# Gate building: column staging moved from the Vector to the Scalar engine, one-hot operations fused, and low-part cuts of weight tiles done in pairs

A Trainium2 kernel in raw Bass, reviewed for correctness before it was run.

## The reference

~~~python
import jax, jax.numpy as jnp
from jax import lax
import numpy as np
D_MODEL = 1024
BATCH = 1
SEQ = 512
DEPTH = 1
CHUNK = 64
MIX_WIDTH = D_MODEL
POOL_WIDTH = MIX_WIDTH // 2
POOL_WINDOWS = (2, 4, 8, 16)
POOL_GROUPS = len(POOL_WINDOWS)
POOL_GROUP_DIM = POOL_WIDTH // POOL_GROUPS
ATTN_WIDTH = MIX_WIDTH - POOL_WIDTH
HEAD_DIM = 64
N_Q_HEADS = ATTN_WIDTH // HEAD_DIM
N_KV_HEADS = 2
GQA_GROUP = N_Q_HEADS // N_KV_HEADS
KV_WIDTH = N_KV_HEADS * HEAD_DIM
WINDOW = 128
WINDOW_CHUNKS = max(1, int(round(WINDOW / CHUNK)))
IN_WIDTH = POOL_WIDTH + ATTN_WIDTH + 2 * KV_WIDTH
PEER_HEADS = 8
PEER_NKEYS = 128
PEER_EXPERTS = PEER_NKEYS * PEER_NKEYS
PEER_TOPK = 16
PEER_QDIM = 256
PEER_HALF = PEER_QDIM // 2
PEER_TOKEN_BLOCK = 128
PLE_DIM = 256
LN_EPS = 1e-5
DEEPNORM_ALPHA = (2.0 * DEPTH) ** 0.25
DEEPNORM_BETA = (8.0 * DEPTH) ** -0.25
kernel_name = "hybrid_pool_swa_peer_deepnorm"
def _layer_norm(x, g, b):
    xf = x.astype(jnp.float32)
    mu = jnp.mean(xf, axis=-1, keepdims=True)
    var = jnp.mean(jnp.square(xf - mu), axis=-1, keepdims=True)
    y = (xf - mu) * lax.rsqrt(var + LN_EPS)
    return (y * g.astype(jnp.float32) + b.astype(jnp.float32)).astype(x.dtype)
def _alibi_slopes(n):
    return np.array([2.0 ** (-8.0 * (h + 1) / n) for h in range(n)], dtype=np.float32)
def _pool_mixer(u, w_groups, scale):
    B, S, _ = u.shape
    ug = u.reshape(B, S, POOL_GROUPS, POOL_GROUP_DIM).astype(jnp.float32)
    cs = jnp.cumsum(ug, axis=1)
    pos1 = jnp.arange(1, S + 1).astype(jnp.float32)[None, :, None]
    outs = []
    for gi, w in enumerate(POOL_WINDOWS):
        c = cs[:, :, gi]
        lag = jnp.pad(c, ((0, 0), (w, 0), (0, 0)))[:, :S]
        cnt = jnp.minimum(pos1, float(w))
        outs.append((c - lag) / cnt - ug[:, :, gi])
    d = jnp.stack(outs, axis=2).astype(u.dtype)
    y = jnp.einsum('bsgc,gcd->bsgd', d, w_groups)
    return y.reshape(B, S, POOL_WIDTH) * scale
def _window_attention(q, k, v, sinks):
    B, S, _ = q.shape
    nc = S // CHUNK
    W = WINDOW_CHUNKS
    L = W * CHUNK
    qc = q.reshape(B, nc, CHUNK, N_KV_HEADS, GQA_GROUP, HEAD_DIM)
    def band(t):
        tc = t.reshape(B, nc, CHUNK, N_KV_HEADS, HEAD_DIM)
        tp = jnp.pad(tc, ((0, 0), (W - 1, 0), (0, 0), (0, 0), (0, 0)))
        return jnp.concatenate([tp[:, j:j + nc] for j in range(W)], axis=2)
    kb, vb = band(k), band(v)
    s = jnp.einsum('bcqkgd,bcskd->bckgqs', qc, kb).astype(jnp.float32) * (HEAD_DIM ** -0.5)
    q_pos = np.arange(CHUNK)[:, None]
    k_off = np.arange(L)[None, :] - (W - 1) * CHUNK
    dist = np.abs(q_pos - k_off).astype(np.float32)
    slopes = _alibi_slopes(N_Q_HEADS).reshape(N_KV_HEADS, GQA_GROUP)
    bias = jnp.asarray(-slopes[:, :, None, None] * dist[None, None])
    valid = (np.arange(nc)[:, None] - (W - 1) + np.arange(L)[None, :] // CHUNK) >= 0
    s = s + bias[None, None]
    s = jnp.where(jnp.asarray(valid)[None, :, None, None, None, :], s, -1e30)
    sink = sinks.astype(jnp.float32).reshape(N_KV_HEADS, GQA_GROUP)[None, None, :, :, None, None]
    m = jnp.maximum(jnp.max(s, axis=-1, keepdims=True), sink)
    e = jnp.exp(s - m)
    pr = e / (jnp.sum(e, axis=-1, keepdims=True) + jnp.exp(sink - m))
    o = jnp.einsum('bckgqs,bcskd->bcqkgd', pr.astype(v.dtype), vb)
    return o.reshape(B, S, ATTN_WIDTH)
def _peer(h, wq, subkeys, u_tab, v_tab):
    B, S, D = h.shape
    T = B * S
    K = PEER_TOPK
    xt = h.reshape(T, D)
    q = (xt @ wq).reshape(T, PEER_HEADS, 2, PEER_HALF).astype(jnp.float32)
    s = jnp.einsum('thpd,hpnd->thpn', q, subkeys.astype(jnp.float32))
    sv, si = lax.top_k(s, K)
    comb = (sv[:, :, 0, :, None] + sv[:, :, 1, None, :]).reshape(T, PEER_HEADS, K * K)
    cs, ci = lax.top_k(comb, K)
    ia = jnp.take_along_axis(si[:, :, 0], ci // K, axis=-1)
    ib = jnp.take_along_axis(si[:, :, 1], ci % K, axis=-1)
    idx = ia * PEER_NKEYS + ib
    g = jax.nn.softmax(cs, axis=-1).astype(h.dtype)
    nb = T // PEER_TOKEN_BLOCK
    def block(args):
        xb, eb, gb = args
        a = jnp.einsum('td,thkd->thk', xb, u_tab[eb])
        w = gb * jax.nn.gelu(a, approximate=False)
        return jnp.einsum('thk,thkd->td', w, v_tab[eb])
    out = lax.map(block, (xt.reshape(nb, PEER_TOKEN_BLOCK, D),
                          idx.reshape(nb, PEER_TOKEN_BLOCK, PEER_HEADS, K),
                          g.reshape(nb, PEER_TOKEN_BLOCK, PEER_HEADS, K)))
    return out.reshape(B, S, D)
def setup_inputs(seed: int = 0) -> dict:
    key = jax.random.key(seed)
    ks = jax.random.split(key, 24)
    f32 = jnp.float32
    D = D_MODEL
    nrm = lambda k, shape, sc: jax.random.normal(k, shape, f32) * sc
    return {
        "x": nrm(ks[0], (BATCH, SEQ, D), 1.0),
        "p": nrm(ks[1], (DEPTH, BATCH, SEQ, PLE_DIM), 1.0),
        "ln_in_g": 1.0 + nrm(ks[2], (D,), 0.02),
        "ln_in_b": nrm(ks[3], (D,), 0.02),
        "w_in": nrm(ks[4], (DEPTH, D, IN_WIDTH), D ** -0.5),
        "pool_w": nrm(ks[5], (DEPTH, POOL_GROUPS, POOL_GROUP_DIM, POOL_GROUP_DIM), POOL_GROUP_DIM ** -0.5),
        "pool_scale": 1.0 + nrm(ks[6], (DEPTH, POOL_WIDTH), 0.02),
        "attn_sinks": nrm(ks[7], (DEPTH, N_Q_HEADS), 0.5),
        "w_o": nrm(ks[8], (DEPTH, MIX_WIDTH, D), MIX_WIDTH ** -0.5 * DEEPNORM_BETA),
        "ln1_g": 1.0 + nrm(ks[9], (DEPTH, D), 0.02),
        "ln1_b": nrm(ks[10], (DEPTH, D), 0.02),
        "peer_wq": nrm(ks[11], (DEPTH, D, PEER_HEADS * PEER_QDIM), D ** -0.5),
        "peer_subkeys": nrm(ks[12], (DEPTH, PEER_HEADS, 2, PEER_NKEYS, PEER_HALF), PEER_HALF ** -0.5),
        "peer_u": nrm(ks[13], (DEPTH, PEER_EXPERTS, D), D ** -0.5),
        "peer_v": nrm(ks[14], (DEPTH, PEER_EXPERTS, D), DEEPNORM_BETA),
        "ple_w": nrm(ks[15], (DEPTH, PLE_DIM, D), PLE_DIM ** -0.5 * DEEPNORM_BETA),
        "ple_gate_w": nrm(ks[16], (DEPTH, D, D), D ** -0.5),
        "ple_gate_b": nrm(ks[17], (DEPTH, D), 0.01),
        "ln2_g": 1.0 + nrm(ks[18], (DEPTH, D), 0.02),
        "ln2_b": nrm(ks[19], (DEPTH, D), 0.02),
    }
def reference(x, p, ln_in_g, ln_in_b, w_in, pool_w, pool_scale, attn_sinks, w_o,
              ln1_g, ln1_b, peer_wq, peer_subkeys, peer_u, peer_v,
              ple_w, ple_gate_w, ple_gate_b, ln2_g, ln2_b):
    h = _layer_norm(x, ln_in_g, ln_in_b)
    s_q = POOL_WIDTH
    s_k = s_q + ATTN_WIDTH
    s_v = s_k + KV_WIDTH
    for i in range(DEPTH):
        z = h @ w_in[i]
        y_pool = _pool_mixer(z[..., :s_q], pool_w[i], pool_scale[i])
        y_attn = _window_attention(z[..., s_q:s_k], z[..., s_k:s_v], z[..., s_v:], attn_sinks[i])
        mix = jnp.concatenate([y_pool, y_attn], axis=-1) @ w_o[i]
        h = _layer_norm(DEEPNORM_ALPHA * h + mix, ln1_g[i], ln1_b[i])
        ffn = _peer(h, peer_wq[i], peer_subkeys[i], peer_u[i], peer_v[i])
        gate = jax.nn.sigmoid(h @ ple_gate_w[i] + ple_gate_b[i])
        ple = gate * (p[i] @ ple_w[i])
        h = _layer_norm(DEEPNORM_ALPHA * h + ffn + ple, ln2_g[i], ln2_b[i])
    return h
_drawn_inputs = setup_inputs
def setup_inputs(seed=0):
    import zlib
    import numpy as np
    out = dict(_drawn_inputs(seed))
    spreads = {}
    factors = {'pool_scale': 2.742,
     'attn_sinks': 18.644,
     'ple_gate_b': 57.938,
     'ln2_g': 8.472,
     'ln2_b': 8.285}
    for name, (base, spread) in spreads.items():
        noise = np.random.default_rng([zlib.crc32(name.encode()), seed]).standard_normal(out[name].shape)
        drawn = base * np.exp(spread * noise) if base else spread * noise
        out[name] = __import__('jax').numpy.asarray(drawn.astype(out[name].dtype))
    for name, factor in factors.items():
        out[name] = (out[name] * factor).astype(out[name].dtype)
    return out
~~~

## The kernel before

This version passed the check below.

Parts that the change does not touch are left out, as marked.

~~~python
from contextlib import ExitStack
import numpy as np
import concourse.bass as bass
from concourse import mybir
F32 = mybir.dt.float32
F16 = mybir.dt.float16
U32 = mybir.dt.uint32
ALU = mybir.AluOpType
ACT = mybir.ActivationFunctionType
AX = mybir.AxisListType
P = 128
D = 1024
T = 512
TT = T // P
ND = TT - 1
TD = ND * P
KD = D // P
HALF = 512
CHUNK = 64
HD = 64
NCH = T // CHUNK
PAIRS = 4
GROUPS = 4
WINDOWS = (2, 4, 8, 16)
PAD = 16
HEADS = 8
K = 16
NKEY = 128
N_IN, N_O, N_Q, N_G, N_U = 10, 8, 16, 8, 128
COLUMNS = ("k", "v", "q0", "q1", "u0", "q2", "u1", "q3", "u2", "u3")
IN_SBUF = {name: i + 1 for i, name in enumerate(COLUMNS)}
T_IN = 0
T_O = T_IN + N_IN
T_Q = T_O + N_O
T_G = T_Q + N_Q
T_U = T_G + N_G
AREA = 21500
RING = 4
SPLIT_AHEAD = 2
LOAD_AHEAD = 6
S_ACT = 16.0
S_W = 256.0
S_V = 16.0
S_G = 64.0
ALPHA = 2.0 ** 0.25
EPS = 1e-5
NEG = -1e30
LOWEST = -3.0e38
U_TOPK = 24
U_SOFTMAX = 8
U_GATES = TD // 8
U_KEPT = 8
POOL_FIRST, POOL_TILES = T_Q + SPLIT_AHEAD, N_Q + N_G + U_TOPK + U_SOFTMAX
U_EARLY = U_TOPK + U_SOFTMAX + U_GATES + U_KEPT
N_BOTH = N_U - U_EARLY
T_BOTH = T_U + U_EARLY
T_LATE = T_BOTH + 2 * N_BOTH
N_LATE = U_EARLY
T_ALL = T_LATE + N_LATE
STORED = (N_LATE - U_KEPT) // 4
EIGHTS = N_BOTH // 8
TOK = 32
GCH = TD // TOK
WIDE, NARROW = 4, 4
N_CAND = WIDE * K + (K - WIDE) * NARROW
HK = HEADS * K
ROW_RING = 8
KEPT_DOTS = 8
EIGHT_DOTS = (24, 24, 24)
EIGHT_SUMS = (24, 24)
assert U_GATES + KEPT_DOTS + sum(EIGHT_DOTS) == HK and sum(EIGHT_SUMS) + N_LATE - 8 == HK
assert len(EIGHT_DOTS) + len(EIGHT_SUMS) == EIGHTS and N_LATE % 8 == 0
BATCH = 16
VG = 4
FINAL_ORDER = (ND, *range(ND))
POOL_ADDS = ((), (0, 1, 2))
# ... lines 77 to 94 left out
class Tally:
    def __init__(self, eng, sem):
        self.eng, self.sem, self.count, self.turns = eng, sem, 0, 0
    def mark(self, instruction):
        instruction.then_inc(self.sem, 1)
        self.count += 1
    def settle(self):
        self.eng.wait_ge(self.sem, self.turns + self.count)
    def link(self, instruction):
        self.mark(instruction)
        self.settle()
def at_least(eng, sem, value):
    if isinstance(value, int) and value <= 0:
        return
    eng.wait_ge(sem, value)
def layer(nc, tiles, u_rows, v_rows, x, ple_in, ple_w, norms, gate_b, small, pool_w, subkeys, alibi, ident, iota_oh, iota_k,
          out):
    gelu_dram = nc.dram_tensor("gelu_scratch", [STORED, P, VG, TD], F32, kind="Internal").ap()
    gates_dram = nc.dram_tensor("gates_scratch", [GCH, P, P, TOK], F32, kind="Internal").ap()
    with ExitStack() as ctx:
        def sb(name, shape, dt=F32):
            return ctx.enter_context(nc.sbuf_tensor(name, shape, dt))
        def sem(name):
            return ctx.enter_context(nc.semaphore(name))
        bank = ctx.enter_context(nc.psum_tensor("bank", [P, 8, HALF], F32))
# ... lines 120 to 143 left out
        taken = [0]
        def part(shape, dt=F32):
            size = int(np.prod(shape)) * (2 if dt == F16 else 4) // 4
            a = area[:, taken[0]:taken[0] + size]
# ... lines 148 to 204 left out
        onehot = ple_gate[:, :, :].rearrange("p a b -> p (a b)").bitcast(F16).rearrange(
            "p (s t n) -> p s t n", s=4, t=BATCH)
        sparse_sum = ple_gate[:, 2 * ND:, :].rearrange("p a n -> p (a n)")
        expert_rows = [*(ple_sb[:, 2 * s:2 * s + 2, :].rearrange("p a n -> p (a n)") for s in range(4)),
                       *(norm_rows[:, s, :] for s in range(2)),
                       *(area[:, AREA - (s + 1) * D:AREA - s * D] for s in range(2))]
        assert taken[0] <= AREA - 2 * D
        expert_f = sb("expert_f", [P, HK])
        expert_id = sb("expert_id", [P, HK], U32)
        dots_now = sb("dots_now", [P, 24])
        dots = sb("dots", [P, HK])
        sparse_w = sb("sparse_w", [P, HK])
        sparse_w_now = sb("sparse_w_now", [P, 24])
        taken[0] = 0
        gate_chunk = part([2, P, TOK])
        onehot_hi = part([2, BATCH, NKEY], F16)
        onehot_lo = part([2, BATCH, NKEY], F16)
        gelu_kept = part([U_KEPT, TD])
        assert taken[0] <= picks_at
        taken[0] = 0
        gelu_in = part([2, VG, TD])
        gates_in = part([2, GCH, VG, TOK])
        weight = part([RING, TD])
        weight_cut = part([RING, 2, TD], F16)
        ident_in, small_in, consts_in, tables_in, ple_loaded, subkeys_in, norms_in = (sem(n) for n in (
            "ident_in", "small_in", "consts_in", "tables_in", "ple_loaded", "subkeys_in", "norms_in"))
        x_in = [sem(f"x_in{t}") for t in range(TT)]
        tile_in = [sem(f"tile_in{s}") for s in range(RING)]
        hi_cut, lo_cut, tile_used = sem("hi_cut"), sem("lo_cut"), sem("tile_used")
        raw_scaled = sem("raw_scaled")
        columns_out = sem("columns_out")
        stats_done, rstd_done, norm_done = sem("stats_done"), sem("rstd_done"), sem("norm_done")
# ... lines 237 to 243 left out
            "probs_turned", "probs_T_done", "pv_done", "o_hi", "o_lo"))
        pool_d_done, pool_prod, pool_own, scale_done, y_hi, y_lo = (sem(n) for n in (
            "pool_d_done", "pool_prod", "pool_own", "scale_done", "y_hi", "y_lo"))
        mix_done, resid_done = sem("mix_done"), sem("resid_done")
        scores_done, scores_out = sem("scores_done"), sem("scores_out")
        ple_prod, ple_out, gate_prod, gate_lin, gate_biased, gate_sig, gated, ple_added = (sem(n) for n in (
            "ple_prod", "ple_out", "gate_prod", "gate_lin", "gate_biased", "gate_sig", "gated", "ple_added"))
        rows_in = [sem(f"rows_in{s}") for s in range(ROW_RING)]
        ids_done, rows_used, dots_done, dots_gelu = (sem(n) for n in (
            "ids_done", "rows_used", "dots_done", "dots_gelu"))
        picks_done, gate_shift, gate_exp, gates_done = (sem(n) for n in (
            "picks_done", "gate_shift", "gate_exp", "gates_done"))
        rows_turned, rows_idx, rows_hi, rows_done = (sem(n) for n in (
            "rows_turned", "rows_idx", "rows_hi", "rows_done"))
        onehot_done, gates_prod, gates_out = sem("onehot_done"), sem("gates_prod"), sem("gates_out")
        gelu_stored = [sem(f"gelu_stored{s}") for s in range(VG)]
        gates_stored = [sem(f"gates_stored{s}") for s in range(2)]
        gates_loaded = [sem(f"gates_loaded{s}") for s in range(2)]
        gelu_loaded = [sem(f"gelu_loaded{s}") for s in range(2)]
        weight_done, weight_hi, weight_lo = sem("weight_done"), sem("weight_hi"), sem("weight_lo")
        experts_done, final_sum, final_done, stored = (sem(n) for n in (
            "experts_done", "final_sum", "final_done", "stored"))
        final_scaled, pool_final = sem("final_scaled"), sem("pool_final")
        dve_own = sem("dve_own")
        block = ctx.enter_context(nc.Block())
        @block.sync
        def _(sp):
            def load(t):
                at_least(sp, lo_cut, t.plus(1 - RING).n)
                src = tiles[t.n] if isinstance(t.n, int) else tiles[bass.ds(t.n, 1)].rearrange("a p n -> (a p) n")
                sp.dma_start(raw[:, t.slot, :], src).then_inc(tile_in[t.slot], 16)
            def store_gelu(group, slot, expert):
                sp.wait_ge(columns_out, N_IN + N_Q + 1 + expert)
                dst = gelu_dram[group, :, slot, :] if isinstance(group, int) else \
                    gelu_dram[bass.ds(group, 1), :, slot, :].rearrange("a p t -> (a p) t")
                sp.dma_start(dst, gelu_out[:, slot, :]).then_inc(gelu_stored[slot], 16)
            def load_gates(group, first, parity):
                at_least(sp, weight_done, VG * (group - 1))
# ... lines 282 to 303 left out
            sp.dma_start(ple_w_sb, ple_w).then_inc(ple_loaded, 16)
            sp.dma_start(iota_oh_sb[:], iota_oh).then_inc(tables_in, 16)
            sp.dma_start(iota_k_sb[:], iota_k).then_inc(tables_in, 16)
            sp.dma_start(gate_b_row[:], gate_b.partition_broadcast(P)).then_inc(tables_in, 16)
# ... lines 308 to 325 left out
            def store_gates(chunk, s, target):
                sp.wait_ge(gates_out, target)
                dst = gates_dram[chunk] if isinstance(chunk, int) else \
                    gates_dram[bass.ds(chunk, 1)].rearrange("a p n t -> (a p) n t")
                sp.dma_start(dst, gate_chunk[:, s]).then_inc(gates_stored[s], 16)
            def build_gates(it):
                for s in range(2):
                    for j in range(4):
# ... lines 334 to 465 left out
        def _(pe):
# ... lines 467 to 569 left out
            def pool_product(g, turned_m):
# ... lines 571 to 573 left out
                nc.tensor.matmul(bank[:, 2 + g % 2, :], pool_w_sb[:, g, :], pool_d[:, g, :],
                                 start=True, stop=True).then_inc(pool_prod, 1)
            pe.wait_ge(ident_in, 16)
            turn_columns()
# ... lines 578 to 619 left out
            def first_mix(t):
                pe.wait_ge(lo_cut, t.n + 1)
                pe.wait_ge(o_lo, 1)
                free = {0: (s_out, 8), 1: (y_lo, GROUPS), 2: (columns_out, N_IN), 3: (o_lo, PAIRS)}
                for tt in (0, 2, 1, 3):
                    pe.wait_ge(*free[tt])
                    for step, (a, b) in enumerate(((0, 0), (0, 1), (1, 0))):
                        for h in range(2):
                            mm = nc.tensor.matmul(bank[:, 2 * tt + h, :], mixT[:, a, 0, tt * P:(tt + 1) * P],
                                                  cut[:, t.slot, b, h * HALF:(h + 1) * HALF],
                                                  start=(step == 0), stop=False)
                mm.then_inc(tile_used, 1)
            first_mix(Tile(T_O))
            for k in range(1, KD - RING):
# ... lines 634 to 648 left out
            def key_scores(hp, j, index):
                pe.wait_ge(columns_out, index + 1)
                at_least(pe, scores_out, hp - 1)
                for t in range(TT):
                    last = nc.tensor.matmul(bank[:, 6 + j % 2, t * P:(t + 1) * P],
# ... lines 654 to 656 left out
                                            start=True, stop=True, skip_group_check=True)
                last.then_inc(scores_done, 1)
            def retrieve(it):
                for j in range(4):
# ... lines 661 to 678 left out
                columns(Tile(T_U + U_TOPK + j), u_index + U_TOPK + j, j % 2, TD, 6)
            pe.wait_ge(gates_done, 1)
            for w in range(3):
                for t in range(ND):
                    last = nc.tensor.transpose(bank[:, w, t * P:(t + 1) * P], picked[:, w, t, :], ident_sb[:])
                last.then_inc(rows_turned, 1)
            pe.wait_ge(rows_idx, 2)
            pe.wait_ge(rows_done, 1)
            def gate_products(q, b):
                pe.wait_ge(onehot_done, q + 1)
                for four in range(4):
                    at_least(pe, gates_out, 4 * q + four - 3)
                    for u in range(4):
                        t = 4 * four + u
                        dst = bank[:, four, u * P:(u + 1) * P]
                        nc.tensor.matmul(dst, onehot[:, b, t, :], onehot_hi[:, b, t, :],
                                         start=True, stop=False, skip_group_check=True)
                        mm = nc.tensor.matmul(dst, onehot[:, b, t, :], onehot_lo[:, b, t, :],
                                              start=False, stop=True, skip_group_check=True)
                    mm.then_inc(gates_prod, 1)
            def build_gates(it):
                for s in range(2):
                    for j in range(4):
                        c = U_TOPK + U_SOFTMAX + 4 * s + j
                        columns(Tile(T_U + c, 8, it), u_index + c + 8 * it, j % 2, TD, 6)
                        if j % 2:
                            gate_products(4 * it + 2 * s + j // 2, j // 2)
            build_gates(0)
            with pe.Fori(1, U_GATES // 8) as it:
                build_gates(it)
            for c in range(U_EARLY - U_KEPT, U_EARLY):
                columns(Tile(T_U + c), u_index + c, c % 2, TD, 6)
            u_index += U_EARLY
# ... lines 712 to 742 left out
            for h in range(2):
                for i, t in enumerate(last):
                    for step, (a, b) in enumerate(((0, 0), (0, 1), (1, 0))):
                        mm = nc.tensor.matmul(bank[:, 2 * (ND - 1) + h, :],
                                              weight_cut[:, i, a, (ND - 1) * P:ND * P],
                                              cut[:, t.slot, b, h * HALF:(h + 1) * HALF],
                                              start=False, stop=(i == RING - 1 and step == 2))
                mm.then_inc(experts_done, 1)
        @block.scalar
        def _(act):
            def split_hi(t):
                act.wait_ge(tile_in[t.slot], 16 * (t.round + 1))
                at_least(act, tile_used, t.n - RING + 1)
                nc.scalar.activation(cut[:, t.slot, 0, :], raw[:, t.slot, :], ACT.Copy,
                                     scale=t.scale).then_inc(hi_cut, 1)
            def scale_and_split_hi(t):
                act.wait_ge(tile_in[t.slot], 16 * (t.round + 1))
                nc.scalar.activation(raw[:, t.slot, :], raw[:, t.slot, :], ACT.Copy,
                                     scale=S_W).then_inc(raw_scaled, 1)
                act.wait_ge(raw_scaled, t.n - POOL_FIRST + 1)
                act.wait_ge(tile_used, t.n - RING + 1)
                nc.scalar.activation(cut[:, t.slot, 0, :], raw[:, t.slot, :], ACT.Copy).then_inc(hi_cut, 1)
            def take_ple(first):
                for b in (first, first + 1):
                    act.wait_ge(ple_prod, b + 1)
                    nc.scalar.activation(ple_sb[:, b, :], bank[:, 4 + b % 2, :], ACT.Copy).then_inc(ple_out, 1)
            def turn_hi(stage, mine=range(2 * TT)):
                for i in mine:
                    t, kh = i // 2, i % 2
                    act.wait_ge(turned, KD * stage + i + 1)
                    nc.scalar.activation(hT[:, 0, 4 * kh:4 * kh + 4, t * P:(t + 1) * P],
                                         bank[:, turn_bank(stage, i), :].rearrange("p (k t) -> p k t", k=4), ACT.Copy,
                                         scale=S_ACT).then_inc(turned_hi, 1)
            def take(n, dst):
                act.wait_ge(tile_used, n + 1)
                nc.scalar.activation(dst, bank[:, 4 + n % 2, :], ACT.Copy,
                                     scale=1 / (S_W * S_ACT)).then_inc(columns_out, 1)
            def exponentials(m):
                act.wait_ge(max_done, m + 1)
# ... lines 782 to 787 left out
            def take_probs_T(m):
                act.wait_ge(probs_turned, m + 1)
                at_least(act, pv_done, m - 1)
                nc.scalar.activation(probs_T[:, m % 2, :], bank[:, 2 + m % 2, :], ACT.Copy).then_inc(probs_T_done, 1)
            def take_o(j):
                act.wait_ge(pv_done, 2 * j + 2)
                nc.scalar.activation(mixT[:, 0, j, :], bank[:, 6 + j % 2, :], ACT.Copy,
                                     scale=S_ACT).then_inc(o_hi, 1)
            def roots(stage, i=None):
                order = norm_order(stage)
# ... lines 798 to 800 left out
                act.wait_ge(stats_done, n + 1)
                nc.scalar.activation(std[:, cols], variance[:, cols], ACT.Sqrt).then_inc(rstd_done, 1)
                act.wait_ge(shift_done, n + 1)
                for m in mine if stage else range(2):
                    t = order[m]
                    nc.scalar.activation(hn[:, t, :], hn[:, t, :], ACT.Identity, bias=shift[:, t:t + 1],
                                         scale=rstd[:, t:t + 1]).then_inc(centred, 1)
            def take_y(g):
                act.wait_ge(pool_prod, g + 1)
                act.wait_ge(scale_done, 1)
                nc.scalar.activation(mixT[:, 0, PAIRS + g, :], bank[:, 2 + g % 2, :], ACT.Copy,
                                     scale=pool_scale_s[:, g:g + 1]).then_inc(y_hi, 1)
            def gain(k):
                act.wait_ge(turned, k + 1)
                nc.scalar.activation(x_turned[:, k, :], bank[:, turn_bank(0, k), :], ACT.Identity,
                                     bias=gain_cols[:, 1, k:k + 1],
                                     scale=gain_cols[:, 0, k:k + 1]).then_inc(gained_by_act, 1)
            def gained_hi(k):
                act.wait_ge(gained_by_act if k % 2 else gained_by_dve, k // 2 + 1)
# ... lines 820 to 845 left out
            for c in range(2):
                nc.scalar.activation(v_band[:, 4 * c:4 * c + 4, :],
                                     bank[:, 6 + c, :].rearrange("p (a b) -> p a b", a=4),
                                     ACT.Copy).then_inc(v_band_done, 1)
            split_hi(Tile(5))
            exponentials(0)
# ... lines 852 to 903 left out
            def take_scores(hp, j):
                act.wait_ge(scores_done, hp + 1)
                dst = scores[:, hp, :] if isinstance(hp, int) else \
                    scores[:, bass.ds(hp, 1), :].rearrange("p a n -> p (a n)")
                nc.scalar.activation(dst, bank[:, 6 + j % 2, :], ACT.Copy).then_inc(scores_out, 1)
            def retrieve(it):
                for j in range(4):
                    t = Tile(T_Q + j, 4, it)
                    scale_and_split_hi(t.plus(SPLIT_AHEAD))
                    act.wait_ge(tile_used, t.n + 1)
                    at_least(act, scores_done, 4 * it + j - 1)
                    nc.scalar.activation(queries[:, j % 2, :], bank[:, 4 + j % 2, :], ACT.Copy,
                                         scale=1 / (S_W * S_ACT)).then_inc(columns_out, 1)
                    if j:
                        take_scores(4 * it + j - 1, j - 1)
# ... lines 919 to 924 left out
            for b in range(8):
                if b < 6:
                    act.wait_ge(gate_prod, b // 2 + 1)
                else:
                    act.wait_ge(tile_used, T_U)
                nc.scalar.activation(ple_gate[:, b, :], bank[:, b, :], ACT.Copy,
                                     scale=1 / (S_W * S_ACT)).then_inc(gate_lin, 1)
            def gelu(t, slot, group=None, used=None, kept=None):
                act.wait_ge(tile_used, t.n + 1)
                dst = gelu_out[:, slot, :]
                if kept is not None:
# ... lines 936 to 940 left out
                nc.scalar.activation(dst, bank[:, 6 + slot % 2, 0:TD], ACT.Gelu,
                                     scale=1 / (S_W * S_ACT)).then_inc(columns_out, 1)
            for j in range(4):
                scale_and_split_hi(Tile(T_U + j + SPLIT_AHEAD))
# ... lines 945 to 950 left out
            for j in range(U_SOFTMAX):
                t = Tile(T_U + U_TOPK + j)
                scale_and_split_hi(t.plus(SPLIT_AHEAD))
                if j == 1:
                    act.wait_ge(gate_shift, 1)
                    nc.scalar.activation(picked[:, 2], picked[:, 2], ACT.Exp).then_inc(gate_exp, 1)
                if j in (3, 5):
                    for tt in (j - 3, j - 2):
                        act.wait_ge(gate_biased, tt + 1)
                        nc.scalar.activation(ple_gate[:, 2 * tt:2 * tt + 2, :], ple_gate[:, 2 * tt:2 * tt + 2, :],
                                             ACT.Sigmoid).then_inc(gate_sig, 1)
                gelu(t, j % 4, (U_TOPK + j) // 4)
            for w in range(2):
                act.wait_ge(rows_turned, w + 1)
                nc.scalar.activation(rows[:, w, :], bank[:, w, 0:TD], ACT.Copy).then_inc(rows_idx, 1)
            def take_gates(q, b, s, chunk_round):
                for four in range(4):
                    act.wait_ge(gates_prod, 4 * q + four + 1)
                    if b == 0 and four == 0:
                        at_least(act, gates_stored[s], 16 * chunk_round)
                    first = BATCH * b + 4 * four
                    nc.scalar.activation(gate_chunk[:, s, :, first:first + 4].rearrange("p n t -> p t n"),
                                         bank[:, four, :].rearrange("p (t n) -> p t n", t=4),
                                         ACT.Copy).then_inc(gates_out, 1)
            def build_gates(it):
                for s in range(2):
                    for j in range(4):
                        c = U_TOPK + U_SOFTMAX + 4 * s + j
                        t = Tile(T_U + c, 8, it)
                        split_hi(t.plus(SPLIT_AHEAD))
                        gelu(t, j, c // 4 + 2 * it)
                        if j % 2:
                            take_gates(4 * it + 2 * s + j // 2, j // 2, s, it)
            build_gates(0)
            with act.Fori(1, U_GATES // 8) as it:
                build_gates(it)
            for j in range(U_KEPT):
                t = Tile(T_BOTH - U_KEPT + j)
                split_hi(t.plus(SPLIT_AHEAD))
                gelu(t, j % 4, kept=j)
            def weight_high(i, slot, last_use):
                act.wait_ge(weight_done, i + 1)
                if last_use is not None:
                    act.wait_ge(tile_used, last_use + 1)
                nc.scalar.activation(weight_cut[:, slot, 0, :], weight[:, slot, :], ACT.Copy).then_inc(weight_hi, 1)
            for i in range(2):
                split_hi(Tile(T_BOTH + i + SPLIT_AHEAD))
                gelu(Tile(T_BOTH + i), i, STORED)
            weight_high(0, 0, None)
            def v_tile(i):
                if isinstance(i, int) and i >= N_BOTH - 2:
                    return T_LATE + i - N_BOTH
# ... lines 1003 to 1025 left out
            for e in range(len(EIGHT_DOTS), EIGHTS):
                both(e)
            def late(e, end=False):
                fixed = isinstance(e, int)
                for v in range(8):
# ... lines 1031 to 1040 left out
            def final_normal(i):
                t = norm_order(2)[i]
                act.wait_ge(shift_done, norm_batch(2, 0) + i)
                nc.scalar.activation(hn[:, t, :], hn[:, t, :], ACT.Identity, bias=shift[:, t:t + 1],
                                     scale=rstd[:, t:t + 1]).then_inc(centred, 1)
            with act.Fori(0, N_LATE // 8 - 1) as e:
                late(e)
            late(N_LATE // 8 - 1, True)
            for i in (1, 2):
                final_root(i)
                final_normal(i)
            final_root(TT - 1)
        @block.vector
        def _(dve):
            own = Tally(dve, dve_own)
            def split_lo(t):
                dve.wait_ge(hi_cut, t.n + 1)
                at_least(dve, tile_used, t.n - RING + 1)
                nc.vector.scalar_tensor_tensor(out=cut[:, t.slot, 1, :], in0=raw[:, t.slot, :], scalar=t.scale,
                                               in1=cut[:, t.slot, 0, :], op0=ALU.mult,
                                               op1=ALU.subtract).then_inc(lo_cut, 1)
            def turn_lo(stage):
                for i in range(2 * TT):
                    t, kh = i // 2, i % 2
                    dve.wait_ge(turned_hi, KD * stage + i + 1)
                    nc.vector.scalar_tensor_tensor(
                        out=hT[:, 1, 4 * kh:4 * kh + 4, t * P:(t + 1) * P],
                        in0=bank[:, turn_bank(stage, i), :].rearrange("p (k t) -> p k t", k=4), scalar=S_ACT,
                        in1=hT[:, 0, 4 * kh:4 * kh + 4, t * P:(t + 1) * P], op0=ALU.mult,
                        op1=ALU.subtract).then_inc(turned_lo, 1)
            def layer_norm(stage, i):
                t = norm_order(stage)[i]
                dve.wait_ge(centred, TT * stage + i + 1)
                dve.wait_ge(norms_in, 16 * (stage + 1))
                nc.vector.tensor_tensor(hn[:, t, :], hn[:, t, :], norm_rows[:, 0, :],
                                        ALU.mult).then_inc(rows_scaled, 1)
            def add_b(stage, i):
# ... lines 1078 to 1123 left out
            def take_o(j):
                dve.wait_ge(o_hi, j + 1)
                nc.vector.scalar_tensor_tensor(out=mixT[:, 1, j, :], in0=bank[:, 6 + j % 2, :], scalar=S_ACT,
                                               in1=mixT[:, 0, j, :], op0=ALU.mult,
                                               op1=ALU.subtract).then_inc(o_lo, 1)
            def take_y(g):
                dve.wait_ge(y_hi, g + 1)
                nc.vector.scalar_tensor_tensor(out=mixT[:, 1, PAIRS + g, :], in0=bank[:, 2 + g % 2, :],
                                               scalar=pool_scale_s[:, g:g + 1], in1=mixT[:, 0, PAIRS + g, :],
                                               op0=ALU.mult, op1=ALU.subtract).then_inc(y_lo, 1)
            nc.vector.memset(kT[:, 0:CHUNK], 0.0).then_inc(pads_zero, 1)
            nc.vector.memset(vT[:, 0:CHUNK], 0.0).then_inc(pads_zero, 1)
# ... lines 1136 to 1150 left out
            def gained_lo(k):
                dve.wait_ge(turned_hi, k + 1)
                nc.vector.scalar_tensor_tensor(out=hT[:, 1, k, :], in0=x_turned[:, k, :], scalar=S_ACT,
                                               in1=hT[:, 0, k, :], op0=ALU.mult, op1=ALU.subtract).then_inc(turned_lo, 1)
            dve.wait_ge(small_in, 16)
            gain(0)
# ... lines 1157 to 1209 left out
            for t in range(TT):
                if t < TT - 1:
                    dve.wait_ge(mix_done, t + 1)
                else:
                    dve.wait_ge(tile_used, T_Q)
                dve.wait_ge(norm_done, t + 1)
                for h in range(2):
# ... lines 1217 to 1230 left out
            def top16(values, index, source, spare):
                rows_n = source.shape[1]
                def settle():
                    own.settle()
                    own.mark(nc.vector.memset(word[:], 0.0))
# ... lines 1236 to 1285 left out
                    own.link(nc.vector.tensor_tensor(hit[:, :, 0:width], hit[:, :, 0:width],
                                                     hit[:, :, width:2 * width], ALU.add))
                for p in range(2):
                    r = slice(TT * p, TT * (p + 1))
                    own.mark(nc.vector.tensor_tensor(picked[:, p, :, K * head:K * (head + 1)], hit[:, r, 0:K],
                                                     hit[:, r, K:2 * K], ALU.add))
                own.mark(nc.vector.tensor_copy(picked[:, 2, :, K * head:K * (head + 1)], sum_v))
                own.settle()
            def top_k(head):
                dve.wait_ge(scores_out, 2 * head + 2)
                top16(top_v.rearrange("p s t k -> p (s t) k"), top_i.rearrange("p s t k -> p (s t) k"),
                      scores[:, 2 * head:2 * head + 2, :].rearrange("p s (t n) -> p (s t) n", t=TT), replaced)
                add_sides()
                top16(sum_v, sum_i, sums, sums_rep)
                pick(head)
            GATES_OWN = 25
            dve.wait_ge(tables_in, 16 * 3)
            for head in range(HEADS):
                top_k(head)
            e_view = picked[:, 2].rearrange("p t (h k) -> p (t h) k", k=K)
            own.link(nc.vector.tensor_copy(e_sum, e_view[:, :, 0]))
            nc.vector.tensor_tensor(e_view, e_view, e_sum.unsqueeze(2).to_broadcast([P, TT * HEADS, K]),
                                    ALU.subtract).then_inc(gate_shift, 1)
            own.link(nc.vector.scalar_tensor_tensor(out=expert_f[:], in0=picked[:, 0, ND, :], scalar=float(NKEY),
                                                    in1=picked[:, 1, ND, :], op0=ALU.mult, op1=ALU.add))
            nc.vector.tensor_copy(expert_id[:], expert_f[:]).then_inc(ids_done, 1)
            def add_gate_b(tt):
                dve.wait_ge(gate_lin, 2 * tt + 2)
                gate_t = ple_gate[:, 2 * tt:2 * tt + 2, :].rearrange("p a n -> p (a n)")
                nc.vector.tensor_tensor(gate_t, gate_t, gate_b_row[:], ALU.add).then_inc(gate_biased, 1)
            add_gate_b(0)
# ... lines 1317 to 1336 left out
            dve.wait_ge(rows_turned, 3)
            nc.vector.tensor_scalar(rows[:, 2, :], bank[:, 2, 0:TD], S_G, None, ALU.mult).then_inc(rows_hi, 1)
            dve.wait_ge(rows_hi, 1)
            nc.vector.scalar_tensor_tensor(out=rows[:, 3, :], in0=bank[:, 2, 0:TD], scalar=S_G, in1=rows[:, 2, :],
                                           op0=ALU.mult, op1=ALU.subtract).then_inc(rows_done, 1)
            dve.wait_ge(rows_done, 1)
            dve.wait_ge(rows_idx, 2)
            def dot(j, g_round):
                dve.wait_ge(rows_in[j % ROW_RING], 16 * (g_round + 1))
                own.settle()
                own.mark(nc.vector.memset(word[:], 0.0))
                slot = expert_rows[j % ROW_RING]
                nc.vector.tensor_tensor_reduce(slot, slot, hn[:, ND, :], 1.0, 0.0, ALU.mult, ALU.add,
                                               dots_now[:, j:j + 1]).then_inc(rows_used, 1)
            def keep_dots(first, count):
                dve.wait_ge(rows_used, first + count)
                own.link(nc.vector.tensor_copy(dots[:, bass.ds(first, count)], dots_now[:, 0:count]))
            def onehots(q, b, first):
                shape = [P, BATCH, NKEY // 2, 2]
                pairs = lambda tile: tile.rearrange("p t (n d) -> p t n d", d=2)
                if not first:
                    dve.wait_ge(gates_prod, 4 * q - 4)
                own.link(nc.vector.tensor_copy(
                    staged[:, b], rows[:, :, bass.ds(BATCH * q, BATCH)].unsqueeze(3).to_broadcast([P, 4, BATCH, 2])))
                cols = [staged[:, b, w].unsqueeze(2).to_broadcast(shape) for w in range(4)]
                keys = iota_oh_sb[:].rearrange("p (n d) -> p n d", d=2).unsqueeze(1).to_broadcast(shape)
                own.mark(nc.vector.tensor_tensor(pairs(onehot[:, b]), keys, cols[0], ALU.is_equal))
                own.mark(nc.vector.tensor_tensor(pairs(onehot[:, 2]), keys, cols[1], ALU.is_equal))
                own.settle()
                own.mark(nc.vector.tensor_tensor(pairs(onehot_hi[:, b]), pairs(onehot[:, 2]), cols[2], ALU.mult))
                nc.vector.tensor_tensor(pairs(onehot_lo[:, b]), pairs(onehot[:, 2]), cols[3],
                                        ALU.mult).then_inc(onehot_done, 1)
            def build_gates(it, first):
                for s in range(2):
                    for j in range(4):
                        c = U_TOPK + U_SOFTMAX + 4 * s + j
                        if j % 2 == 0:
                            q = 4 * it + 2 * s + j // 2
                            if not (first and s == 0 and j == 0):
                                dve.wait_ge(onehot_done, q)
                            onehots(q, j // 2, first and s == 0)
                        split_lo(Tile(T_U + c + SPLIT_AHEAD, 8, it))
                        dot(4 * s + j, it)
            dve.wait_ge(lo_cut, POOL_FIRST + POOL_TILES)
            build_gates(0, True)
            keep_dots(0, 8)
            before = own.count
            def build_gates_loop(it):
                own.turns, own.count = GATES_OWN * (it - 1), before
                build_gates(it, False)
                keep_dots(8 * it, 8)
                assert own.count - before == GATES_OWN, own.count - before
            with dve.Fori(1, U_GATES // 8) as it:
                build_gates_loop(it)
            own.turns, own.count = 0, before + GATES_OWN * (U_GATES // 8 - 1)
            for c in range(U_KEPT):
                split_lo(Tile(T_BOTH - U_KEPT + c + SPLIT_AHEAD))
# ... lines 1394 to 1416 left out
            def weight_low(i, slot):
                dve.wait_ge(weight_hi, i + 1)
                nc.vector.tensor_tensor(weight_cut[:, slot, 1, :], weight[:, slot, :], weight_cut[:, slot, 0, :],
                                        ALU.subtract).then_inc(weight_lo, 1)
            def weights_now(first, count):
                dve.wait_ge(rows_used, HK + first)
# ... lines 1423 to 1578 left out
def _tables():
# ... lines 1580 to 1583 left out
    alibi = np.tile(-slopes[None, :, None] * dist[:, None, :], (2, 1, 1)).astype(np.float32)
# ... lines 1585 to 1589 left out
def kernel(x, p, ln_in_g, ln_in_b, w_in, pool_w, pool_scale, attn_sinks, w_o, ln1_g, ln1_b, peer_wq,
# ... lines 1591 to 1636 left out
    args = [nc.dram_tensor(f"{n}_dram", v_.shape, mybir.dt.from_np(v_.dtype), kind="ExternalInput").ap()
            for n, v_ in arrays.items()]
    out = nc.dram_tensor("out_dram", [T, D], F32, kind="ExternalOutput").ap()
# ... lines 1640 to 1643 left out
~~~

## The change

The gate-building loop is limited by the number of Vector instructions, so the change takes work off that engine. The Scalar engine now copies each batch of index and gate columns into `staged`, one batch ahead, and announces it with `staged_done`. The four one-hot operations of a batch become two wider ones, with the high and low parts side by side in `onehot_parts`. The low-part cut handles two ring slots per instruction and raises `lo_cut` by two.

~~~diff
--- before.py
+++ after.py
@@ -216,10 +216,9 @@
         sparse_w = sb("sparse_w", [P, HK])
         sparse_w_now = sb("sparse_w_now", [P, 24])
         taken[0] = 0
         gate_chunk = part([2, P, TOK])
-        onehot_hi = part([2, BATCH, NKEY], F16)
-        onehot_lo = part([2, BATCH, NKEY], F16)
+        onehot_parts = part([2, 2 * BATCH, NKEY], F16).rearrange("p b (w t) n -> p b w t n", w=2)
         gelu_kept = part([U_KEPT, TD])
         assert taken[0] <= picks_at
         taken[0] = 0
         gelu_in = part([2, VG, TD])
@@ -255,8 +254,9 @@
             "picks_done", "gate_shift", "gate_exp", "gates_done"))
         rows_turned, rows_idx, rows_hi, rows_done = (sem(n) for n in (
             "rows_turned", "rows_idx", "rows_hi", "rows_done"))
         onehot_done, gates_prod, gates_out = sem("onehot_done"), sem("gates_prod"), sem("gates_out")
+        staged_done = sem("staged_done")
         gelu_stored = [sem(f"gelu_stored{s}") for s in range(VG)]
         gates_stored = [sem(f"gates_stored{s}") for s in range(2)]
         gates_loaded = [sem(f"gates_loaded{s}") for s in range(2)]
         gelu_loaded = [sem(f"gelu_loaded{s}") for s in range(2)]
@@ -690,11 +690,11 @@
                     at_least(pe, gates_out, 4 * q + four - 3)
                     for u in range(4):
                         t = 4 * four + u
                         dst = bank[:, four, u * P:(u + 1) * P]
-                        nc.tensor.matmul(dst, onehot[:, b, t, :], onehot_hi[:, b, t, :],
+                        nc.tensor.matmul(dst, onehot[:, b, t, :], onehot_parts[:, b, 0, t, :],
                                          start=True, stop=False, skip_group_check=True)
-                        mm = nc.tensor.matmul(dst, onehot[:, b, t, :], onehot_lo[:, b, t, :],
+                        mm = nc.tensor.matmul(dst, onehot[:, b, t, :], onehot_parts[:, b, 1, t, :],
                                               start=False, stop=True, skip_group_check=True)
                     mm.then_inc(gates_prod, 1)
             def build_gates(it):
                 for s in range(2):
@@ -962,8 +962,13 @@
                 gelu(t, j % 4, (U_TOPK + j) // 4)
             for w in range(2):
                 act.wait_ge(rows_turned, w + 1)
                 nc.scalar.activation(rows[:, w, :], bank[:, w, 0:TD], ACT.Copy).then_inc(rows_idx, 1)
+            def stage(q, b):
+                act.wait_ge(onehot_done, q - 1)
+                nc.scalar.activation(staged[:, b],
+                                     rows[:, :, bass.ds(BATCH * q, BATCH)].unsqueeze(3).to_broadcast([P, 4, BATCH, 2]),
+                                     ACT.Copy).then_inc(staged_done, 1)
             def take_gates(q, b, s, chunk_round):
                 for four in range(4):
                     act.wait_ge(gates_prod, 4 * q + four + 1)
                     if b == 0 and four == 0:
@@ -971,20 +976,26 @@
                     first = BATCH * b + 4 * four
                     nc.scalar.activation(gate_chunk[:, s, :, first:first + 4].rearrange("p n t -> p t n"),
                                          bank[:, four, :].rearrange("p (t n) -> p t n", t=4),
                                          ACT.Copy).then_inc(gates_out, 1)
-            def build_gates(it):
+            def build_gates(it, last=False):
                 for s in range(2):
                     for j in range(4):
                         c = U_TOPK + U_SOFTMAX + 4 * s + j
                         t = Tile(T_U + c, 8, it)
                         split_hi(t.plus(SPLIT_AHEAD))
                         gelu(t, j, c // 4 + 2 * it)
+                        if j % 2 == 0 and not (last and s == 1 and j == 2):
+                            stage(4 * it + 2 * s + j // 2 + 1, 1 - j // 2)
                         if j % 2:
                             take_gates(4 * it + 2 * s + j // 2, j // 2, s, it)
+            act.wait_ge(rows_done, 1)
+            nc.scalar.activation(staged[:, 0], rows[:, :, 0:BATCH].unsqueeze(3).to_broadcast([P, 4, BATCH, 2]),
+                                 ACT.Copy).then_inc(staged_done, 1)
             build_gates(0)
-            with act.Fori(1, U_GATES // 8) as it:
+            with act.Fori(1, U_GATES // 8 - 1) as it:
                 build_gates(it)
+            build_gates(U_GATES // 8 - 1, True)
             for j in range(U_KEPT):
                 t = Tile(T_BOTH - U_KEPT + j)
                 split_hi(t.plus(SPLIT_AHEAD))
                 gelu(t, j % 4, kept=j)
@@ -1058,8 +1069,14 @@
                 at_least(dve, tile_used, t.n - RING + 1)
                 nc.vector.scalar_tensor_tensor(out=cut[:, t.slot, 1, :], in0=raw[:, t.slot, :], scalar=t.scale,
                                                in1=cut[:, t.slot, 0, :], op0=ALU.mult,
                                                op1=ALU.subtract).then_inc(lo_cut, 1)
+            def split_lo_pair(t):
+                dve.wait_ge(hi_cut, t.n + 2)
+                at_least(dve, tile_used, t.n + 1 - RING + 1)
+                nc.vector.scalar_tensor_tensor(out=cut[:, t.slot:t.slot + 2, 1, :], in0=raw[:, t.slot:t.slot + 2, :],
+                                               scalar=t.scale, in1=cut[:, t.slot:t.slot + 2, 0, :], op0=ALU.mult,
+                                               op1=ALU.subtract).then_inc(lo_cut, 2)
             def turn_lo(stage):
                 for i in range(2 * TT):
                     t, kh = i // 2, i % 2
                     dve.wait_ge(turned_hi, KD * stage + i + 1)
@@ -1297,9 +1314,9 @@
                       scores[:, 2 * head:2 * head + 2, :].rearrange("p s (t n) -> p (s t) n", t=TT), replaced)
                 add_sides()
                 top16(sum_v, sum_i, sums, sums_rep)
                 pick(head)
-            GATES_OWN = 25
+            GATES_OWN = 13
             dve.wait_ge(tables_in, 16 * 3)
             for head in range(HEADS):
                 top_k(head)
             e_view = picked[:, 2].rearrange("p t (h k) -> p (t h) k", k=K)
@@ -1351,22 +1368,20 @@
             def keep_dots(first, count):
                 dve.wait_ge(rows_used, first + count)
                 own.link(nc.vector.tensor_copy(dots[:, bass.ds(first, count)], dots_now[:, 0:count]))
             def onehots(q, b, first):
-                shape = [P, BATCH, NKEY // 2, 2]
-                pairs = lambda tile: tile.rearrange("p t (n d) -> p t n d", d=2)
+                shape = [P, 2, BATCH, NKEY // 2, 2]
+                pairs = lambda tile: tile.rearrange("p w t (n d) -> p w t n d", d=2)
+                keys = iota_oh_sb[:].rearrange("p (n d) -> p n d", d=2).unsqueeze(1).unsqueeze(1).to_broadcast(shape)
+                cols = [staged[:, b, w:w + 2].unsqueeze(3).to_broadcast(shape) for w in (0, 2)]
+                dve.wait_ge(staged_done, q + 1)
                 if not first:
                     dve.wait_ge(gates_prod, 4 * q - 4)
-                own.link(nc.vector.tensor_copy(
-                    staged[:, b], rows[:, :, bass.ds(BATCH * q, BATCH)].unsqueeze(3).to_broadcast([P, 4, BATCH, 2])))
-                cols = [staged[:, b, w].unsqueeze(2).to_broadcast(shape) for w in range(4)]
-                keys = iota_oh_sb[:].rearrange("p (n d) -> p n d", d=2).unsqueeze(1).to_broadcast(shape)
-                own.mark(nc.vector.tensor_tensor(pairs(onehot[:, b]), keys, cols[0], ALU.is_equal))
-                own.mark(nc.vector.tensor_tensor(pairs(onehot[:, 2]), keys, cols[1], ALU.is_equal))
-                own.settle()
-                own.mark(nc.vector.tensor_tensor(pairs(onehot_hi[:, b]), pairs(onehot[:, 2]), cols[2], ALU.mult))
-                nc.vector.tensor_tensor(pairs(onehot_lo[:, b]), pairs(onehot[:, 2]), cols[3],
-                                        ALU.mult).then_inc(onehot_done, 1)
+                own.link(nc.vector.tensor_tensor(pairs(onehot[:, b:3:2 - b]), keys, cols[0], ALU.is_equal))
+                nc.vector.tensor_tensor(
+                    pairs(onehot_parts[:, b]),
+                    onehot[:, 2].rearrange("p t (n d) -> p t n d", d=2).unsqueeze(1).to_broadcast(shape),
+                    cols[1], ALU.mult).then_inc(onehot_done, 1)
             def build_gates(it, first):
                 for s in range(2):
                     for j in range(4):
                         c = U_TOPK + U_SOFTMAX + 4 * s + j
@@ -1374,9 +1389,9 @@
                             q = 4 * it + 2 * s + j // 2
                             if not (first and s == 0 and j == 0):
                                 dve.wait_ge(onehot_done, q)
                             onehots(q, j // 2, first and s == 0)
-                        split_lo(Tile(T_U + c + SPLIT_AHEAD, 8, it))
+                            split_lo_pair(Tile(T_U + c + SPLIT_AHEAD, 8, it))
                         dot(4 * s + j, it)
             dve.wait_ge(lo_cut, POOL_FIRST + POOL_TILES)
             build_gates(0, True)
             keep_dots(0, 8)
~~~

## The check

The check is the build for the chip, then a run in the instruction-level simulator with its race detector on. The run must end, and the outputs must be finite and agree with the reference within bounds. The ways it can end:

A. it passes
B. a data race: two accesses to the same memory (SBUF, PSUM or DRAM) that nothing orders, a PSUM bank conflict among them
C. a semaphore race: a wait that different increments can meet, or an increment or clear that is not ordered with a wait and can change what the wait sees
D. deadlock or hang: instructions wait on each other for ever, whether the build finds the cycle, the simulator stops, or the run times out
E. NaN or inf turns up in an output or on the way
F. wrong values: finite, but they differ from the reference by more than the check allows
G. a read of memory that was never written or still holds another tile's data, or an access out of bounds
H. the build refuses the kernel: no space, an operand or instruction that the hardware rules do not allow, or a check of the builder such as low-precision accumulation
I. the chip stops the program with an error

## The review, before the run

**Initial staging (least trusted).** The Scalar engine writes `rows[:, 0]` and `rows[:, 1]`, each with `.then_inc(rows_idx, 1)`. Its next instructions are `act.wait_ge(rows_done, 1)` and an activation that reads `rows[:, :, 0:BATCH]`, all four planes.
- Planes 2 and 3 are ordered. The Vector engine writes plane 2, waits on `rows_hi`, writes plane 3 and raises `rows_done`.
- Planes 0 and 1 need `rows_idx >= 2`, and the Scalar engine does not wait for it.
- `rows_done` does not carry that order. The Vector engine reaches it through `rows_turned >= 3` and `rows_hi >= 1`, and `dve.wait_ge(rows_idx, 2)` stands after it. `rows_turned` comes from PE transposes that do not depend on `rows_idx`.
- So this is a same-engine read after write with no semaphore. The old staging copy ran on the Vector engine behind both waits.
- The kernel treats such pairs as needing a wait: `scale_and_split_hi` waits on its own `raw_scaled`, and `gained_hi` on `gained_by_act`. The Trainium skill's VectorE page says that engine order alone does not make a same-engine read after write safe, and includes a ScalarE accumulator case.
- In time the write probably lands first, since two Vector operations precede `rows_done`. A detector that goes by ordering would still report it.

**Later stagings.** `stage(1, 1)` waits for `onehot_done >= 0`, which is nothing. But `gelu` before it waits for `tile_used` of tile 74, and PE raised that after `pe.wait_ge(rows_idx, 2)` and `pe.wait_ge(rows_done, 1)`. These are safe.

**`staged` reuse.** `stage(q, b)` overwrites what batch q-2 read, and `onehot_done >= q-1` means that batch's multiply is done. The compare before it was settled by `own.link`. Parity holds: q even uses b = 0.

**`staged_done` count.** One at the start, then batches 1 to 23: four per trip for `it` 0 to 4 and three in the last trip. The wait is `q + 1`, at most 24, and the last read of `rows` ends at column 384.

**One-hot buffers.** `onehot[:, b:3:2 - b]` gives slots 0 and 2, or 1 and 2. Column 0 goes to the left operand and column 1 to slot 2; columns 2 and 3 go to the high and low parts, matching PE. `gates_prod >= 4*q - 4` frees the pair used by q-2. The wait on `onehot_done >= q` protects slot 2. `onehot_parts` takes the same 4096 words.

**Pair cut.** The first tile is 42 + 32 + 2 = 76, slot 0; the next is 78, slot 2. No pair wraps. `hi_cut >= t.n + 2` and `tile_used >= t.n - 2` cover both tiles. The gpsimd share ends at 76 and the last pair is 122 and 123; the next single cut is 124.

**Deadlock.** At even step c the Vector engine needs the high cut of c+3, made at Scalar step c+1. That needs `gelu(c)`, whose low cut came from the previous pair, and `stage(q+1)`, which needs only batch q-1. The load of c+3 needs tile c-1 cut, also earlier. No cycle appears in the code shown; the SP loop is partly hidden.

**Tally.** Four linked compares, eight memsets and one kept copy make 13, which agrees with `GATES_OWN = 13`.

**Operand shapes.** The fused operands have four free dimensions as written. The staged columns collapse to three, since the plane step of 32 equals 16 times 2. Output and repeated slot 2 collapse to two or fewer. A builder that does not collapse would refuse them. An increment of 2 on a compute instruction is a smaller doubt.

**Numerics.** The copies, compares and products carry the same values as before.

Chances: A 25%, B 59%, C 2%, D 3%, E 1%, F 2%, G 1%, H 6%, I 1%.
Forecast: B.

## The result

The version failed with a data race.

~~~text
RaceCondition: Single-core race (core 0)
READ(area) without proper synchronization with prior op WRITE(area) which is Activation instruction #317, but this READ is only synchronized with Activation instructions through #314.
Prior Instruction I-6892 : ACT Activation wait:S[rows_turned]>=1 out=[dt.float16@area_set+33920:[[43000, 128], [1, 384]]] in=[dt.float32@bank_set:[[4096, 128], [1, 384]], 0, 1, 0] func=ActivationFunctionType.Copy  update:S[rows_idx]++1
Current Instruction I-6896 : ACT Activation wait:S[rows_done]>=1 out=[dt.float16@area_set+35456:[[43000, 128], [1, 128]]] in=[dt.float16@area_set+33920:[[43000, 128], [384, 4], [1, 16], [0, 2]], 0, 1, 0] func=ActivationFunctionType.Copy  update:S[staged_done]++1
~~~

## The repair

A later version passed the same check. Against the failing version:

~~~diff
--- before.py
+++ after.py
@@ -958,19 +958,19 @@
                     for tt in (j - 3, j - 2):
                         act.wait_ge(gate_biased, tt + 1)
                         nc.scalar.activation(ple_gate[:, 2 * tt:2 * tt + 2, :], ple_gate[:, 2 * tt:2 * tt + 2, :],
                                              ACT.Sigmoid).then_inc(gate_sig, 1)
                 gelu(t, j % 4, (U_TOPK + j) // 4)
             for w in range(2):
                 act.wait_ge(rows_turned, w + 1)
                 nc.scalar.activation(rows[:, w, :], bank[:, w, 0:TD], ACT.Copy).then_inc(rows_idx, 1)
             def stage(q, b):
-                act.wait_ge(onehot_done, q - 1)
+                at_least(act, onehot_done, q - 1)
                 nc.scalar.activation(staged[:, b],
                                      rows[:, :, bass.ds(BATCH * q, BATCH)].unsqueeze(3).to_broadcast([P, 4, BATCH, 2]),
                                      ACT.Copy).then_inc(staged_done, 1)
             def take_gates(q, b, s, chunk_round):
                 for four in range(4):
                     act.wait_ge(gates_prod, 4 * q + four + 1)
                     if b == 0 and four == 0:
                         at_least(act, gates_stored[s], 16 * chunk_round)
                     first = BATCH * b + 4 * four
@@ -983,18 +983,19 @@
                         c = U_TOPK + U_SOFTMAX + 4 * s + j
                         t = Tile(T_U + c, 8, it)
                         split_hi(t.plus(SPLIT_AHEAD))
                         gelu(t, j, c // 4 + 2 * it)
                         if j % 2 == 0 and not (last and s == 1 and j == 2):
                             stage(4 * it + 2 * s + j // 2 + 1, 1 - j // 2)
                         if j % 2:
                             take_gates(4 * it + 2 * s + j // 2, j // 2, s, it)
             act.wait_ge(rows_done, 1)
+            act.wait_ge(rows_idx, 2)
             nc.scalar.activation(staged[:, 0], rows[:, :, 0:BATCH].unsqueeze(3).to_broadcast([P, 4, BATCH, 2]),
                                  ACT.Copy).then_inc(staged_done, 1)
             build_gates(0)
             with act.Fori(1, U_GATES // 8 - 1) as it:
                 build_gates(it)
             build_gates(U_GATES // 8 - 1, True)
             for j in range(U_KEPT):
                 t = Tile(T_BOTH - U_KEPT + j)
                 split_hi(t.plus(SPLIT_AHEAD))
~~~

## Which parts matter

Each of these was run through the same check:

- only the part of the repair at lines 967 to 967 (from `act.wait_ge(onehot_done, q - 1)`) of the failing version: failed with a data race, as before
- only the part of the repair at lines 992 to 992 (from `nc.scalar.activation(staged[:, 0], rows[:, :, 0:BATCH].unsqueeze(3).to`) of the failing version: passed the check

## Why

**The fault.** The change moves the copy of columns into `staged` from the Vector engine to the Scalar engine. The first of these copies stands after `act.wait_ge(rows_done, 1)` and reads `rows[:, :, 0:BATCH]`, which is part of all four planes of `rows`.

The planes have two writers:
- The Scalar engine writes planes 0 and 1 in `for w in range(2)`, and each write ends with `.then_inc(rows_idx, 1)`.
- The Vector engine writes plane 2 (`rows_hi`) and then plane 3 (`rows_done`).

The wait on `rows_done` orders the copy after planes 2 and 3 only. In the Vector engine's code the increment of `rows_done` follows `dve.wait_ge(rows_turned, 3)` and `dve.wait_ge(rows_hi, 1)`. The line `dve.wait_ge(rows_idx, 2)` comes after it. `rows_turned` is raised by PE transposes, and PE waits on `rows_idx` only after them. So no semaphore that the copy has seen follows from `rows_idx`. Only Scalar program order stands between the writes of planes 0 and 1 and the read, and the race detector does not accept that.

**The message.** The prior instruction waits on `rows_turned` >= 1 and updates `rows_idx`, so it is the `w = 0` write. It covers 384 elements from `area_set+33920`, which is plane 0. The current instruction reads from the same 33920 with `[384, 4]`, so four planes 384 apart, and it updates `staged_done`. Its output starts at 35456, which is 33920 + 4 · 384, directly behind `rows`. The read is synchronized only through Activation #314 and the write is #317.

The version before the change did the copy on the Vector engine inside `onehots`, behind both `dve.wait_ge(rows_done, 1)` and `dve.wait_ge(rows_idx, 2)`. The move carried over the first wait and left the second behind.

**The repair.** The line that cures it is `act.wait_ge(rows_idx, 2)`. `rows_idx` is raised twice in all, once per plane, so the value 2 means that both Scalar writes have completed. This is a real order between producer and reader and does not merely silence the check. The run with that part alone passed. A wait for 1 would order plane 0 and leave plane 1 in the same position; that was not run.

The other line, `at_least(act, onehot_done, q - 1)`, has nothing to do with the failure. In `build_gates(0)` the first staging has q = 4·0 + 2·0 + 0 + 1 = 1, so the old line waited for 0, which always holds. `at_least` only leaves that wait out. That part alone failed as before.

The stagings inside `build_gates` did not need a line of their own, since the version with only the added wait passed. That wait stands before them too. By the code they also come after `gelu`, whose `tile_used` wait needs PE to have gone past `pe.wait_ge(rows_idx, 2)`.

**Not settled.** The message names plane 0 only. That plane 1 would have been reported next is read from the code. The output values of the failing version are not shown.

## On a chip

Harm is possible but not shown: the Trainium skill's VectorE page measures stale same-engine reads after writes with no semaphore between them on trn2, mostly on VectorE and once with a ScalarE accumulator output used as the next operation's scale. By the code, if the Scalar engine lags, `rows_done` may already be raised and the copy follows the plane 1 write with no delay; stale indices there would give wrong one-hots for the first batch. This exact pair of Scalar instructions was not run on a chip.

## The review in hindsight

The review was right and named the pair of instructions that the tool reports. The deciding step was to ask which planes `rows_done` vouches for, and to find that `dve.wait_ge(rows_idx, 2)` "stands after it". It then closed the other way round through PE by noting that the transposes do not depend on `rows_idx`. Comparing with the old place of the copy, "behind both waits", showed which wait had been lost.

It also separated this staging from the later ones through the `tile_used` wait in `gelu`. The runs do not test that separation, because the added wait stands before all the stagings on the same engine. It judged `onehot_done >= 0` to be "nothing", and the check passed both with that wait and without it, once `rows_idx` was waited for.

One flaw: "In time the write probably lands first, since two Vector operations precede `rows_done`" assumes that the Scalar engine starts its two writes not much later than the Vector engine starts its own. No line shown makes the Vector engine wait for that.

## What to carry to other kernels

When an operation moves to another engine, list every wait that stood before it on the old engine and carry over each one that its operands need, including the waits on the new engine's own earlier writes. Check as well which orders the old engine gave by its own program order or its own semaphore. For a read that spans several planes, check the semaphore of each plane's writer. A semaphore raised by another engine than the writer vouches for the write only if that engine had waited for the write, directly or through others, before raising it. For a read of what the same engine wrote, program order on the Scalar or Vector engine does not replace the wait: the race detector refuses it here, and the Trainium skill's VectorE page reports stale reads from it on trn2.
